# A change to a kernel

A Trainium2 kernel in raw Bass. Each change is traced through the code before it is run; then its result is given, and at the end why.

## The inputs

From the reference program:

~~~python
D_MODEL = 1024
BATCH = 1
SEQ = 1024
DEPTH = 1
DEC_BATCH = 8
DEC_SEQ = 4
PAST_LEN = 8192
PAGE_SIZE = 128
D_CONV = D_MODEL
CONV_W = 3
N_HEADS = 4
DK = D_MODEL // (2 * N_HEADS)
DV = D_MODEL // N_HEADS
D_QK = N_HEADS * DK
D_V = N_HEADS * DV
D_FF = 4 * D_MODEL
CHUNK = 128
GATE_CAP = 15.0
EPS = 1e-6
IN_SIZES = (D_CONV, D_CONV, D_CONV, D_QK, D_QK, D_V, D_V, N_HEADS, N_HEADS, D_MODEL, D_MODEL)
N_IN = 3 * D_CONV + 2 * D_QK + 2 * D_V + 2 * N_HEADS + 2 * D_MODEL
kernel_name = "hybrid_conv_mlstm_adaln_decode_step"
_drawn_inputs = setup_inputs
def setup_inputs(seed: int = 0) -> dict:
    key = jax.random.key(seed)
    ks = jax.random.split(key, 24)
    nrm = jax.random.normal
    f = jnp.float32
    b_gate = jnp.concatenate([0.5 * nrm(ks[0], (DEPTH, N_HEADS), f),
                              4.0 + 0.5 * nrm(ks[1], (DEPTH, N_HEADS), f)], axis=-1)
    return {
        "x_prompt": nrm(ks[2], (BATCH, SEQ, D_MODEL), f),
        "x_sample": nrm(ks[3], (DEC_BATCH, DEC_SEQ, D_MODEL), f),
        "state_conv": nrm(ks[4], (DEPTH, DEC_BATCH, CONV_W - 1, D_CONV), f),
        "state_C": 0.1 * nrm(ks[5], (DEPTH, DEC_BATCH, N_HEADS, DK, DV), f),
        "state_n": 0.1 * nrm(ks[6], (DEPTH, DEC_BATCH, N_HEADS, DK), f),
        "state_m": nrm(ks[7], (DEPTH, DEC_BATCH, N_HEADS), f),
        "c_prompt": nrm(ks[8], (BATCH, D_MODEL), f),
        "c_sample": nrm(ks[9], (DEC_BATCH, D_MODEL), f),
        "w_ada": 0.5 * D_MODEL ** -0.5 * nrm(ks[10], (DEPTH, D_MODEL, 6 * D_MODEL), f),
        "b_ada": 0.1 * nrm(ks[11], (DEPTH, 6 * D_MODEL), f),
        "g_norm1": 1.0 + 0.05 * nrm(ks[12], (DEPTH, D_MODEL), f),
        "g_norm2": 1.0 + 0.05 * nrm(ks[13], (DEPTH, D_MODEL), f),
        "w_in": D_MODEL ** -0.5 * nrm(ks[14], (DEPTH, D_MODEL, N_IN), f),
        "b_gate": b_gate,
        "conv_w": CONV_W ** -0.5 * nrm(ks[15], (DEPTH, CONV_W, D_CONV), f),
        "conv_b": 0.02 * nrm(ks[16], (DEPTH, D_CONV), f),
        "hn_g": 1.0 + 0.05 * nrm(ks[17], (DEPTH, D_V), f),
        "w_out": D_MODEL ** -0.5 * nrm(ks[18], (DEPTH, D_MODEL, D_MODEL), f),
        "w_up": D_MODEL ** -0.5 * nrm(ks[19], (DEPTH, D_MODEL, D_FF), f),
        "w_down": D_FF ** -0.5 * nrm(ks[20], (DEPTH, D_FF, D_MODEL), f),
        "g_final": 1.0 + 0.05 * nrm(ks[21], (D_MODEL,), f),
    }
def setup_inputs(seed=0):
    import zlib
    import numpy as np
    out = dict(_drawn_inputs(seed))
    spreads = {}
    factors = {'conv_b': 8.0, 'hn_g': 8.0, 'g_norm2': 2.9}
    for name, (base, spread) in spreads.items():
        noise = np.random.default_rng([zlib.crc32(name.encode()), seed]).standard_normal(out[name].shape)
        drawn = base * np.exp(spread * noise) if base else spread * noise
        out[name] = __import__('jax').numpy.asarray(drawn.astype(out[name].dtype))
    for name, factor in factors.items():
        out[name] = (out[name] * factor).astype(out[name].dtype)
    return out
~~~

## The kernel

This version passes the check below. Parts that the changes do not touch are left out, as marked.

~~~python
from contextlib import ExitStack
import concourse.bass as bass
from concourse import mybir
from concourse.alu_op_type import AluOpType as ALU
F32 = mybir.dt.float32
F32R = mybir.dt.float32r
ACT = mybir.ActivationFunctionType
P = 128
D = 1024
KT = D // P
TP = 1024
SB, ST = 8, 4
NS = SB * ST
T = TP + NS
BLK = T // 3
LP = TP - 2 * BLK
H, DK, DV = 4, 128, 256
L = 128
NC = TP // L
FF = 4 * D
FT = FF // P // 8
EPS = 1e-6
CAP = 15.0
KSCALE = DK ** -0.5
# ... lines 25 to 33 stand in the diff
Y_GROUPS = [(b * BLK + g, n) for b in range(3) for g, n in GROUPS]
POOL_H2 = [(1, k) for k in range(KT)] + [(2, k) for k in range(KT // 2, KT)]
H2_DVE = [(b, k) for b in range(3) for k in range(KT) if (b, k) not in POOL_H2]
class Count:
    def __init__(self, eng, sem):
        self.eng, self.sem, self.base, self.n = eng, sem, 0, 0
    def mark(self, ins):
        ins.then_inc(self.sem, 1)
        self.n += 1
        return self.base + self.n
    def wait(self, value):
        self.eng.wait_ge(self.sem, value)
    def link(self, ins):
        self.wait(self.mark(ins))
    def turn(self, base, i, per):
        self.base, self.n = base + i * per, 0
def layer_kernel(nc, I, O):
    ctx = ExitStack()
    early, startup, gates, mixer, mlstm, outp, mlp, final = (ExitStack() for _ in range(8))
    def sb(name, shape, dt=F32, scope=ctx):
        return scope.enter_context(nc.sbuf_tensor(name, shape, dt))
    def sem(name):
        return ctx.enter_context(nc.semaphore(name))
# ... lines 57 to 62 left out
    A = sb("A", [P, KT, T])
    raw = sb("raw", [P, 2, 1024])
# ... lines 65 to 68 left out
    MOD = sb("MOD", [P, 48, NB])
    S1 = sb("S1", [P, KT, NB])
    S2 = sb("S2", [P, KT, NB])
    PC = sb("PC", [P, PROWS])
# ... lines 73 to 77 left out
    NT_ = sb("NT_", [P, NS])
    SCV = sb("SCV", [P, KT, 16])
    NCV = sb("NCV", [P, KT, 18])
    ss = sb("ss", [P, 9])
    rs = sb("rs", [P, 9])
    epsc = sb("epsc", [P, 1])
    cS = sb("cS", [P, KT, P], F32R, scope=early)
    cT = sb("cT", [P, KT, NB], scope=early)
    GW = sb("GW", [P, KT, P], F32R, scope=early)
    wg = sb("wg", [P, KT, 2 * H], scope=early)
    M0s = sb("M0s", [H, SB], scope=early)
    MP = sb("MP", [H, NC], scope=early)
    PM = sb("PM", [H, 1], scope=early)
    SMo = sb("SMo", [H, SB], scope=early)
# ... lines 92 to 98 stand in the diff
    alo = sb("alo", [P, 2, 1024], F32R, scope=gates)
    zr = sb("zr", [P, 2, T], scope=gates)
    GT = sb("GT", [36, T], scope=gates)
# ... lines 102 to 152 left out
    Y = sb("Y", [P, 2, D], scope=mlp)
    R = sb("R", [P, 3, T], scope=mlp)
    YS = sb("YS", [P, KT, NS], scope=mlp)
    GF = sb("GF", [P, D], scope=mlp)
    mlp.close()
    RSTD = Y[:].rearrange("p a n -> p (a n)")[:, 0:T]
# ... lines 159 to 173 stand in the diff
    fin1_mm fin1_copy st_out so_evac sg_evac merged split_hi xs_in0 xs_in1 xtr_done xtr_copy x2_done sq_done rms_sqrt
    h2_t h2_tp h2_hi h2_lo hs_t hs_hi hs_lo sqa_done rms_mm rms_diag rstd_mm rstd_done as_done relu_done rr_done act_hi act_lo down_done down_free y_mm y_sq y_std y_done y_out0 y_out1 gf_in dve_step act_step
# ... lines 176 to 182 stand in the diff
    y_out = [s["y_out0"], s["y_out1"]]
    z_out = [s["z_out0"], s["z_out1"]]
    acc_done = [s[f"acc_done{b}"] for b in range(3)]
    acc_free = [s[f"acc_free{b}"] for b in range(3)]
    w_in = I["w_in"].rearrange("l (k p) n -> (l p) k n", p=P)
    w_out = I["w_out"].rearrange("l (k p) n -> (l p) k n", p=P)
    w_up = I["w_up"].rearrange("l (k p) n -> (l p) k n", p=P)
    w_down = I["w_down"].rearrange("l (k p) n -> (l p) k n", p=P)
    w_ada = I["w_ada"].rearrange("l (k p) n -> (l p) k n", p=P)
    x_p = I["x_prompt"].rearrange("a (b p) n -> p (a b) n", p=P)
# ... lines 193 to 195 left out
    ADA0 = [0, 2, 1, 3]
# ... lines 197 to 199 left out
    def y_rows(r, n):
        return Y[0:n, r % 2, :] if r < 8 else R[0:n, 2, 0:D]
    block = ctx.enter_context(nc.Block())
    @block.sync
    def _(sp):
        def tile(t, slot, src):
            if not (isinstance(t, int) and t < 2):
                sp.wait_ge(s["lo_done"], t - 1)
            k = src.shape[1]
# ... lines 209 to 238 stand in the diff
            sp.dma_start(araw[:, slot, :].rearrange("p (k n) -> p k n", k=2),
                         w_ada[:, 2 * q:2 * q + 2, bass.ds(c0, 512)]).then_inc(araw_in[slot], 16)
        atile(0, 0, 0, 2048)
        atile(1, 1, 1, 2048)
        def phase1(h, first_next=None):
            cols = [WV + 256 * h, WV + P + 256 * h, WQ + P + P * h, WK + P + P * h]
            for k in range(4):
                t = T1_ + 4 * h + k
                for x in range(2):
                    a = 2 * k + x + 2
                    if isinstance(h, int) and h == H - 1 and a >= 8:
                        continue
                    atile(8 * h + a, x, a % 4, 2048 + 1024 * h + 512 * (a // 4))
                if isinstance(h, int) and h == H - 1 and k >= 2:
                    tile(t + 2, k % 2, w_in[:, :, [XC, CG][k - 2]:][:, :, 0:P])
                else:
                    tile(t + 2, k % 2, w_in[:, :, bass.ds(cols[k], P)])
# ... lines 256 to 259 left out
        def stage(c):
            if isinstance(c, int) and c == 0:
                sp.wait_ge(z_out[0], 32 * 2 * H)
                sp.wait_ge(z_out[1], 32 * 2 * H)
                sp.wait_ge(s["r_out"], 32)
                sp.wait_ge(s["cols_mm"], 1)
                sp.wait_ge(s["a_used"], 32)
# ... lines 267 to 316 left out
        def load_xs(n, slot):
            sp.dma_start(xs[:, slot, 0:8, :], x_p[:, :, bass.ds(n * P, P)]).then_inc(xs_in[slot], 16)
            sp.dma_start(xs[0:NS, slot, 8, :], x_s[:, bass.ds(n * P, P)]).then_inc(xs_in[slot], 16)
# ... lines 320 to 342 left out
        sp.dma_start(GF[:], I["g_final"].rearrange("(o n) -> o n", o=1).broadcast_to([P, D])).then_inc(s["gf_in"], 16)
# ... lines 344 to 388 left out
            pool.tensor_tensor(HB[:, 6 + i % 3, 0:a1 - a0], AS[:, k, a0:a1], RSTD[:, a0:a1], ALU.mult) \
                .then_inc(s["h2_tp"], 1)
    POOL_STEPS = 11
# ... lines 392 to 431 stand in the diff
            if not (isinstance(a, int) and a < 2):
# ... lines 433 to 438 stand in the diff
        def phase1(h):
            last = isinstance(h, int) and h == H - 1
            for k in range(4):
                t, slot = T1_ + 4 * h + k, k % 2
                if not (last and k == 3):
                    for x in range(2):
                        ahi_(8 * h + 2 * k + 2 + x, x)
                if not (isinstance(h, int) and h == 0 and k < 2):
                    act.wait_ge(z_out[slot], 64 * h + 32 * (k // 2))
                for b, (a0, a1) in enumerate(BLOCKS):
                    act.wait_ge(acc_done[b], P1_ + 4 * h + k + 1)
                    if b < 2:
                        act.activation(zr[:, slot, a0:a1], PB[:, b, 0:BLK], ACT.Copy).then_inc(acc_free[b], 1)
                    else:
                        act.activation(zr[:, slot, a0:TP], PB[:, b, 0:LP], ACT.Copy)
                        act.activation(zr[:, slot, TP:T].rearrange("p (u b t) -> p b u t", u=2, t=ST),
                                       PB[:, b, LP:BLK].rearrange("p (b u t) -> p b u t", u=2, t=ST),
                                       ACT.Copy).then_inc(acc_free[b], 1)
                hi(t + 2, slot)
                act.wait_ge(acc_free[2], P1_ + 4 * h + k + 1)
                act.dma_start(zp_d[bass.ds(4 * h + k, 1)].rearrange("o p n -> (o p) n"), zr[:, slot, 0:TP]) \
                   .then_inc(z_out[slot], 16)
                act.dma_start(zs_d.rearrange("(u h) k p n -> k h p u n", u=2)[k, bass.ds(h, 1)]
                              .rearrange("o p u n -> (o p) u n"),
                              zr[:, slot, TP:T].rearrange("p (u n) -> p u n", u=2)).then_inc(z_out[slot], 16)
        def gate_acts():
            act.wait_ge(s["gate_sum"], 1)
            own.link(act.activation(TH[:], GT[:], ACT.Tanh, bias=bg15[:, 0:1], scale=1.0 / CAP))
            own.link(act.activation(GT[32:36, :], TH[32:36, :], ACT.Exp, scale=-CAP))
            act.activation(GT[32:36, :], GT[32:36, :], ACT.Ln, bias=1.0).then_inc(s["gate_act"], 1)
# ... lines 469 to 472 left out
        act.wait_ge(s["gate_rows"], 1)
        act.dma_start(rp_d, RR[:, 0:TP]).then_inc(s["r_out"], 16)
        act.dma_start(rs_d.rearrange("(u h) n -> h u n", u=2), RR[:, TP:T].rearrange("h (u n) -> h u n", u=2)) \
           .then_inc(s["r_out"], 16)
        act.dma_start(O["p_m"].rearrange("l b h -> h (l b)"), PM[:], allow_slow_non_contiguous=True).then_inc(s["m_out"], 16)
        act.dma_start(O["s_m"].rearrange("l b h -> h (l b)"), SMo[:], allow_slow_non_contiguous=True).then_inc(s["m_out"], 16)
        phase1(3)
        act.wait_ge(s["cols_mm"], 1)
# ... lines 481 to 487 left out
        act.activation(COLS[:, :, MR], cs[:, :, MR], ACT.Exp, scale=-1.0).then_inc(s["cols_done"], 1)
        act.wait_ge(z_out[0], 32 * 2 * H)
        act.wait_ge(z_out[1], 32 * 2 * H)
        act.wait_ge(s["r_out"], 32)
        act.wait_ge(s["m_out"], 32)
        def phase2(c):
            first = isinstance(c, int) and c == 0
# ... lines 495 to 508 left out
            for b, (a0, a1) in enumerate(BLOCKS):
                act.wait_ge(acc_done[b], P2_ + 4 * c + 1)
                ins = act.activation(G1[:, a0:a1], PB[:, b, 0:BLK], ACT.Copy)
                ins.then_inc(acc_free[b], 1)
# ... lines 513 to 517 left out
            act.activation(HTU[:], M[0:16, 4, 0:DV], ACT.Square, accum_out=sc1[:, 0:1]).then_inc(s["ss_done"], 1)
# ... lines 519 to 525 left out
            for b, (a0, a1) in enumerate(BLOCKS):
                act.wait_ge(acc_done[b], P2_ + 4 * c + 4)
                ins = act.activation(U[:, a0:a1], PB[:, b, 0:BLK], ACT.Sigmoid)
                ins.then_inc(acc_free[b], 1)
# ... lines 530 to 539 left out
        def phase3(j):
            first = isinstance(j, int) and j == 0
            act.wait_ge(s["a_done"] if first else s["merged"], NC if first else j)
            for k, buf in enumerate((G1, U)):
                for b, (a0, a1) in enumerate(BLOCKS):
                    act.wait_ge(acc_done[b], P3_ + 2 * j + k + 1)
                    act.activation(buf[:, a0:a1], PB[:, b, 0:BLK], ACT.Sigmoid).then_inc(acc_free[b], 1)
# ... lines 547 to 552 left out
        for k in range(KT):
            act.wait_ge(s["merged"], k + 1)
            if k == 0:
                act.wait_ge(acc_done[2], P4_)
            act.activation(XH[:, k, :], A[:, k, :], ACT.Copy).then_inc(s["split_hi"], 1)
        hi(T4_ + 1, 1)
        def phase4(i):
            for x in range(2):
# ... lines 561 to 563 left out
                if not (isinstance(i, int) and n == 0):
                    act.wait_ge(acc_free[2], P4_ + n)
                act.activation(xT[:, 0:TP], M[:, 0:2, :].rearrange("p a n -> p (a n)"), ACT.Copy)
                act.activation(xT[:, TP:T], M[:, 2, 0:NS], ACT.Copy).then_inc(s["xtr_copy"], 1)
                if not last:
                    act.wait_ge(acc_free[2], P4_ + n + 1)
# ... lines 570 to 576 left out
        def square(b):
            a0, a1 = BLOCKS[b]
            act.wait_ge(acc_free[b], P4_ + KT)
            act.wait_ge(s["sqa_done"], KT - 1)
            act.activation(SQ[:, a0:a1], A[:, KT - 1, a0:a1], ACT.Square).then_inc(s["sq_done"], 1)
# ... lines 582 to 588 left out
        def rstd(b):
# ... lines 590 to 593 left out
            act.activation(RSTD[:, a0:a1], M[:, b, 0:BLK], ACT.Copy).then_inc(s["rstd_done"], 1)
        def h2_hi(b, k):
            a0, a1 = BLOCKS[b][0], min(BLOCKS[b][1], TP)
            if (b, k) in POOL_H2:
                i = POOL_H2.index((b, k))
                act.wait_ge(s["h2_tp"], i + 1)
                src = HB[:, 6 + i % 3, 0:a1 - a0]
            else:
                i = H2_DVE.index((b, k))
                act.wait_ge(s["h2_t"], i + 1)
                src = HB[:, i % 6, 0:a1 - a0]
            act.activation(XH[:, k, a0:a1], src, ACT.Identity, bias=MOD[:, 24 + k, 0:1]).then_inc(s["h2_hi"], 1)
# ... lines 606 to 629 left out
        def phase5(f, last=False):
            for m in range(FT):
                if not (isinstance(f, int) and f == 0 and m == 0):
                    act.wait_ge(s["act_lo"], FT * f + m)
                for b, (a0, a1) in enumerate(BLOCKS):
                    act.wait_ge(acc_done[b], P5_ + 12 * f + m + 1)
                    act.activation(R[:, 0, a0:a1], PB[:, b, 0:BLK], ACT.Relu).then_inc(acc_free[b], 1)
# ... lines 637 to 639 left out
            if last:
                act.wait_ge(acc_done[2], P5_ + 12 * f + FT)
                for d in (2, 3):
                    t = T5_ + 8 * f + 4 + d
                    act.wait_ge(raw_in[d % 2], 8 * (t - d % 2) + 16)
                    act.activation(XH[:, d - 2, 0:1024], raw[:, d % 2, :], ACT.Copy).then_inc(s["hi_done"], 1)
# ... lines 646 to 652 left out
        for r, (_, n) in enumerate(Y_GROUPS):
            act.wait_ge(s["y_mm"], r + 1)
            act.activation(R[0:n, r % 2, 0:D], y_psum(r, n), ACT.Square, accum_out=ss[0:n, r:r + 1]).then_inc(s["y_sq"], 1)
            act.wait_ge(s["y_sq"], r + 1)
            act.activation(rs[0:n, r:r + 1], ss[0:n, r:r + 1], ACT.Sqrt, bias=epsc[0:n, 0:1], scale=1.0 / D) \
               .then_inc(s["y_std"], 1)
    @block.tensor
    def _(pe):
        def turn(dst, src):
# ... lines 662 to 686 stand in the diff
            for x in range(4):
                ins = turn(PB[:, 2, 64 * q + 16 * x:64 * q + 16 * x + NB], AROW[0:NB, P * x:P * x + P])
            ins.then_inc(s["rowt_done"], 1)
        def xturn(b):
            n = P if b < 8 else NS
            pe.wait_ge(s["xn_done"], b + 1)
            if b >= 2:
                pe.wait_ge(s["xt_free"], b - 1)
            dst = M if b % 2 == 0 else PB
            for k in range(KT):
# ... lines 697 to 726 stand in the diff
                                start=(k == 0 and j == 0), stop=(k == n_k - 1 and j == 2))
            return ins
        def product(p, slot, xh, xl, n_k, w_stride, w_off, before=None):
            for b, (a0, a1) in enumerate(BLOCKS):
                pe.wait_ge(acc_free[b], p)
                for k in range(n_k):
                    if before is not None:
                        before(b, k)
                    ins = k_tile(b, whi[:, slot], wlo[:, slot], w_stride * k + w_off, xh, xl, k, n_k, a0, a1)
# ... lines 736 to 742 stand in the diff
                    ins = k_tile(b, whi[:, slot], wlo[:, slot], w_stride * k, xh, xl, k, n_k, a0, a1)
                    if k == n_k - 1:
                        ins.then_inc(acc_done[b], 1)
        def wide(t, p, slot, ready=None, before=None):
            pe.wait_ge(s["lo_done"], t + 1)
            if ready is None:
# ... lines 749 to 774 stand in the diff
            for kind, row in ((GM, GMR), (WS, WSR), (MR, MRR)):
                j = (c * 3 + kind) * H
                turn(M[:, 0, j:j + H], row[:, c * L:(c + 1) * L])
        for kind, row in ((GM, GMR), (WS, WSR), (MR, MRR)):
            for u in range(2):
                ins = turn(M[0:16, 1, 8 * kind + H * u:8 * kind + H * u + H], row[:, TP + 16 * u:TP + 16 * u + 16])
        ins.then_inc(s["cols_mm"], 1)
        def phase2(c):
            first = isinstance(c, int) and c == 0
            pe.wait_ge(s["z_in"], 16 * c + 16)
            pe.wait_ge(s["zu_in"], 16 * c + 16)
            if first:
                pe.wait_ge(s["cols_done"], 1)
                pe.wait_ge(s["mod_done"], 12)
# ... lines 789 to 803 left out
            turn(M[0:16, 4, 384:512], ZU[:, 1, :]).then_inc(s["upre_done"], 1)
# ... lines 805 to 847 left out
        turn(M[0:H, 3, 0:P], CA[:, :, DV]).then_inc(s["fin1_mm"], 1)
# ... lines 849 to 853 left out
        def phase4(i):
            for x in range(2):
# ... lines 856 to 863 left out
                turn(M[:, 2, 0:NS], xs[0:NS, x, 8, :]).then_inc(s["xtr_done"], 1)
# ... lines 865 to 914 left out
        def last_down(f, act_ready):
            def part(b, n, k):
# ... lines 917 to 931 left out
            for b in range(3):
                for n in range(KT):
# ... lines 934 to 936 left out
                    if q == 0:
                        for x in range(3):
                            pe.wait_ge(acc_free[x], P5_ + 12 * f + FT)
# ... lines 940 to 946 left out
                        for x in range(3):
                            part(0, x, FT - 1).then_inc(s["down_done"], 1)
# ... lines 949 to 966 left out
    def _(dve):
        own = Count(dve, s["dve_step"])
        link, mark = own.link, own.mark
        def stt(out, in0, scalar, in1, op0, op1):
            return dve.scalar_tensor_tensor(out=out, in0=in0, scalar=scalar, in1=in1, op0=op0, op1=op1)
        def lo(t, slot):
            dve.wait_ge(s["hi_done"], t + 1)
            dve.tensor_tensor(wlo[:, slot, :], raw[:, slot, :], whi[:, slot, :].bitcast(F32), ALU.subtract) \
               .then_inc(s["lo_done"], 1)
        def alo_(a, slot):
            dve.wait_ge(s["ahi_done"], a + 1)
            dve.tensor_tensor(alo[:, slot, :], araw[:, slot, :], ahi[:, slot, :].bitcast(F32), ALU.subtract) \
               .then_inc(s["alo_done"], 1)
        dve.memset(epsc[:], EPS)
        dve.memset(bg15[:], 0.0).then_inc(s["sm_done"], 1)
        dve.memset(cS[:].bitcast(F32), 0.0)
        dve.memset(GW[:].bitcast(F32), 0.0)
# ... lines 984 to 1011 stand in the diff
                              PC[:, BAR + j:BAR + j + 4].rearrange("p (x o) -> p x o", o=1).to_broadcast([P, 4, NB]), ALU.add) \
               .then_inc(s["mod_done"], 1)
        def xnorm(g):
            dve.wait_ge(s["xrt_done"], g + 1)
            if g < 2:
                link(dve.reciprocal(rs[:, 3 * g:3 * g + 3], rs[:, 3 * g:3 * g + 3]))
            else:
                link(dve.reciprocal(rs[:, 6:8], rs[:, 6:8]))
                link(dve.reciprocal(rs[0:NS, 8:9], rs[0:NS, 8:9]))
# ... lines 1021 to 1054 stand in the diff
        def phase1(h):
            last = isinstance(h, int) and h == H - 1
            for k in range(4):
                if not (last and k == 3):
                    for x in range(2):
                        alo_(8 * h + 2 * k + 2 + x, x)
                q = 4 + 2 * h + k // 2
                if k % 2 == 1:
                    dve.wait_ge(s["a_used"], 8 * h + 4 * (k // 2) + 4)
                    dve.wait_ge(s["rowt_done"], q)
                    dve.tensor_copy(AROW[:], M[:, 4, :]).then_inc(s["arow_done"], 1)
                    lo(T1_ + 4 * h + k + 2, k % 2)
                    dve.wait_ge(s["rowt_done"], q + 1)
                    ps = M[:, 3, :].rearrange("p (x c) -> p x c", c=P)
                    dst = MOD[:, bass.ds(4 * q, 4), :]
                    link(dve.tensor_tensor(dst, ps[:, :, 0:NB],
                                           PC[:, bass.ds(BAR + 4 * q, 4)].rearrange("p (x o) -> p x o", o=1).to_broadcast([P, 4, NB]),
                                           ALU.add))
                    dve.tensor_tensor(dst, ps[:, :, 32:32 + NB], dst, ALU.add).then_inc(s["mod_done"], 1)
# ... lines 1074 to 1084 stand in the diff
        def chunks(ap):
            return ap[:, 0:TP].rearrange("p (c n) -> p c n", n=L)
        def steps(ap):
            return ap[:, TP:T].rearrange("p (b t) -> p b t", t=ST)
# ... lines 1089 to 1094 left out
        def gate_cumsum():
            dve.wait_ge(s["gate_act"], 1)
# ... lines 1097 to 1105 left out
        def gate_max():
# ... lines 1107 to 1129 left out
            dve.tensor_tensor(units(MRR), nat(MU), nat(NB0), sub).then_inc(s["gate_rows"], 1)
# ... lines 1131 to 1137 left out
        dve.wait_ge(s["mod_done"], 12)
        link(stt(S2[:], MOD[:, 32:40, :], 1.0, PC[:, G2R:G2R + 8].rearrange("p (x o) -> p x o", o=1).to_broadcast([P, KT, NB]),
                 ALU.add, ALU.mult))
        dve.wait_ge(s["cols_done"], 1)
        dve.wait_ge(z_out[0], 32 * 2 * H)
        dve.wait_ge(z_out[1], 32 * 2 * H)
        dve.wait_ge(s["r_out"], 32)
        dve.wait_ge(s["a_used"], 32)
# ... lines 1146 to 1153 left out
        def phase2(c, last=False):
            own.turn(base2, c, PER2)
            first = isinstance(c, int) and c == 0
# ... lines 1157 to 1161 left out
            stt(EU[:], RU[0:16, :], cols[:, GM:GM + 1], CMS[:], ALU.add, ALU.min).then_inc(s["ex_done"], 1)
# ... lines 1163 to 1167 left out
            own.wait(own.base + own.n)
# ... lines 1169 to 1176 left out
            stt(EU[:], M[0:16, 4, 0:16], KSCALE, EU[:], ALU.mult, ALU.mult).then_inc(s["p_done"], 1)
# ... lines 1178 to 1207 left out
            for b, (a0, a1) in enumerate(BLOCKS):
                dve.wait_ge(acc_done[b], P2_ + 4 * c + 2)
                if b == 0:
                    dve.wait_ge(acc_free[2], P2_ + 4 * c + 1)
                if b < 2:
                    dve.tensor_tensor(U[:, 2 + a0:2 + a1], PB[:, b, 0:BLK], G1[:, a0:a1], ALU.mult).then_inc(acc_free[b], 1)
                else:
                    dve.tensor_tensor(U[:, 2 + a0:2 + TP], PB[:, b, 0:LP], G1[:, a0:TP], ALU.mult)
                    dve.tensor_tensor(us[:, :, 2:6], PB[:, b, LP:BLK].rearrange("p (b t) -> p b t", t=ST),
                                      G1[:, TP:T].rearrange("p (b t) -> p b t", t=ST), ALU.mult).then_inc(acc_free[b], 1)
# ... lines 1218 to 1232 left out
            stt(g1s, us[:, :, 2:6], cw(2), g1s, ALU.mult, ALU.add).then_inc(s["conv_done"], 1)
# ... lines 1234 to 1238 left out
            stt(CU[:, 0, :], CU[:, 0, :], DECU[:, 0:1], M[:, 4, 0:DV + 1], ALU.mult, ALU.add).then_inc(s["ucup0_upd"], 1)
            dve.wait_ge(s["conv_done"], c + 1)
            for b, (a0, a1) in enumerate(BLOCKS):
                dve.wait_ge(acc_done[b], P2_ + 4 * c + 3)
# ... lines 1243 to 1477 left out
def kernel(**inputs):
# ... lines 1479 to 1482 left out
    arrays, I, O = {}, {}, {}
    for name in _INS:
        a = np.ascontiguousarray(inputs[name])
        arrays[f"in_{name}"] = a
        I[name] = nc.dram_tensor(f"in_{name}", a.shape, F32, kind="ExternalInput").ap()
    for name, shape in _OUTS.items():
        O[name] = nc.dram_tensor(f"out_{name}", shape, F32, kind="ExternalOutput").ap()
# ... lines 1490 to 1492 left out
~~~

## The check

Each version is built for the chip and then run in the instruction-level simulator with its race detector on. The run must end, and the outputs must be finite and agree with the reference within bounds. A version can fail by a data race, a semaphore race, a deadlock, NaN or inf, wrong values, a read of memory that it has not written, or a refusal by the build. The simulator fills memory that was never written with NaN and refuses most reads of bytes that still belong to an earlier tile. The race detector takes semaphore waits and drains, with what follows from them, as order. Queue order serves between TensorE's matmuls and transposes, except in the row-tile case below; on another engine it does not order a compute instruction's write after an earlier compute instruction's read, whatever the distance. It also counts as data races, when nothing orders them, two engines on one PSUM bank and 32-partition quadrant, reads included; two matmuls from different row tiles of one tiling mode into one bank and quadrant; and two Pool instructions in which different Q7 cores both read or both write the same 16 partitions, the cores being counted from each operand's start partition. A wait on an engine's compute instruction covers its earlier compute instructions. Most reads of SBUF or PSUM bytes last written under another tensor's name are refused, padding included.

## Change 1, to the kernel above

~~~diff
--- before.py
+++ after.py
@@ -25,9 +25,10 @@
 NB = 1 + SB
 XC, BG, CG, WQ, WK, WV, WO, WGATE, GA, GB = 0, 1024, 2048, 3072, 3584, 4096, 5120, 6144, 6152, 7176
 T1_, T2_, T3_, T4_, T5_ = 0, 16, 48, 64, 72
-P1_, P2_, P3_, P4_, P5_ = 1, 17, 49, 65, 73
+P1_, P2_, P3_, P4_, P5_ = 0, 16, 48, 64, 72
 NT = 136
 G1R, G2R, CBR, CWR, HNR, BAR, PROWS = 0, 8, 16, 24, 48, 56, 104
+RING0 = 7
 GM, WS, MR = range(3)
 BLOCKS = [(0, BLK), (BLK, 2 * BLK), (2 * BLK, T)]
 GROUPS = [(g, min(P, BLK - g)) for g in range(0, BLK, P)]
@@ -92,7 +93,8 @@
     bg15 = sb("bg15", [36, 1], scope=early)
     AROW = sb("AROW", [P, 512], scope=early)
     xin = sb("xin", [P, 9, D], scope=startup)
-    araw0 = sb("araw0", [P, 8, 1024], scope=startup)
+    araw0 = sb("araw0", [P, RING0, 1024], scope=startup)
+    junk = sb("junk", [P, D], scope=startup)
     startup.close()
     araw = sb("araw", [P, 2, 1024], scope=gates)
     ahi = sb("ahi", [P, 2, 1024], F32R, scope=gates)
@@ -159,15 +161,15 @@
     HB = R[:].rearrange("p a (b n) -> p (a b) n", b=3)
     CR = A[:, 0, :]
     CG_ = A[:, 1, :]
-    PR = A[:, 2, 0:P]
-    SNR = A[:, 2, P:2 * P]
-    SCR = A[:, 3, :]
+    SCR = raw[:, 0, :]
+    PR = raw[:, 1, 0:P]
+    SNR = raw[:, 1, P:2 * P]
     PB = ctx.enter_context(nc.psum_tensor("PB", [P, 3, 512], F32))
     M = ctx.enter_context(nc.psum_tensor("M", [P, 5, 512], F32))
     names = """c_in p_in small_in raw0 raw1 hi_done lo_done acc_done0 acc_done1 acc_done2 acc_free0
     acc_free1 acc_free2 ada0_mm ada_done arow_done rowt_done mod_done xsq_done xrt_done xn_done xt_done
     xt_free pool_done csig_done ct_done ct_used gw_done sm_done h_hi h_lo hf_done
-    araw_in0 araw_in1 ahi_done alo_done a_used z_evac z_out0 z_out1 gate_sum gate_act gate_rows r_out cols_mm cols_done
+    araw_in0 araw_in1 ahi_done alo_done a_used z_evac z_out0 z_out1 gate_mm gate_sum gate_act gate_rows r_out cols_mm cols_done
     m_out z_in zu_in rb_in cu_in cu_out qk_done kt_done vt_done upre_done num_done unum_done cup_done ucup0_done
     ucup1_done ht_done uht_done ib_exp e_exp vt_copy vtu_copy ss_done std_done ex_done qi_done cn_done p_done kw_done
     var_done ht_ready c_upd ucup0_upd ucup1_upd hm_done xc_evac conv_done sig_done a_done
@@ -176,7 +178,7 @@
     x2n_done ys_done merged_lo""".split()
     s = {n: sem(n) for n in names}
     xr = [sem(f"x_in{b}") for b in range(9)]
-    ar0 = [sem(f"ada_in{b}") for b in range(8)]
+    ar0 = [sem(f"ada_in{b}") for b in range(RING0)]
     raw_in = [s["raw0"], s["raw1"]]
     araw_in = [s["araw_in0"], s["araw_in1"]]
     xs_in = [s["xs_in0"], s["xs_in1"]]
@@ -209,30 +211,57 @@
             sp.dma_start(raw[:, slot, :].rearrange("p (k n) -> p k n", k=k), src).then_inc(raw_in[slot], 16)
         sp.dma_start(CR[0:1, 0:D], I["c_prompt"]).then_inc(s["c_in"], 16)
         sp.dma_start(CR[1:NB, 0:D], I["c_sample"]).then_inc(s["c_in"], 16)
-        for name, r0, n in (("g_norm1", G1R, 8), ("g_norm2", G2R, 8), ("conv_b", CBR, 8), ("hn_g", HNR, 8),
-                            ("b_ada", BAR, 48)):
-            sp.dma_start(PR[r0:r0 + n, :], I[name].rearrange("l (r p) -> (l r) p", p=P)).then_inc(s["p_in"], 16)
-        sp.dma_start(PR[CWR:CWR + 24, :], I["conv_w"].rearrange("l w (r p) -> (l w r) p", p=P)).then_inc(s["p_in"], 16)
-        def ada0(n):
-            if n >= 8:
-                sp.wait_ge(s["ada0_mm"], n - 7)
-            c = ADA0[n // 4] * 512
-            k = n % 4 * 2
-            sp.dma_start(araw0[:, n % 8, :].rearrange("p (k n) -> p k n", k=2),
-                         w_ada[:, k:k + 2, c:c + 512]).then_inc(ar0[n % 8], 16)
-        for n in range(8):
-            ada0(n)
-        for b in range(9):
+        params = [(I[name].rearrange("l (r p) -> (l r) p", p=P), r0, n) for name, r0, n in
+                  (("b_ada", BAR, 48), ("g_norm1", G1R, 8), ("g_norm2", G2R, 8), ("conv_b", CBR, 8), ("hn_g", HNR, 8))]
+        params.append((I["conv_w"].rearrange("l w (r p) -> (l w r) p", p=P), CWR, 24))
+        def param(i):
+            src, r0, n = params[i]
+            sp.dma_start(PR[r0:r0 + n, :], src).then_inc(s["p_in"], 16)
+        def load_x(b):
             if b < 8:
                 sp.dma_start(xin[:, b, :], x_p[:, b, :]).then_inc(xr[b], 16)
             else:
                 sp.dma_start(xin[0:NS, b, :], x_s).then_inc(xr[b], 16)
-        for n in range(8, 16):
+        def ada0(n):
+            if n >= RING0:
+                sp.wait_ge(s["ada0_mm"], n - RING0 + 1)
+            c = ADA0[n // 4] * 512
+            k = n % 4 * 2
+            sp.dma_start(araw0[:, n % RING0, :].rearrange("p (k n) -> p k n", k=2),
+                         w_ada[:, k:k + 2, c:c + 512]).then_inc(ar0[n % RING0], 16)
+        for b in range(3):
+            load_x(b)
+            param(2 * b)
+            param(2 * b + 1)
+        ada0(0)
+        sp.dma_start(SNR[0:NS, :], I["state_n"].rearrange("l b h d -> (l b h) d")).then_inc(s["p_in"], 16)
+        ada0(1)
+        sp.dma_start(SCR[0:16, 0:D], I["state_conv"].rearrange("l b w n -> (l b w) n")).then_inc(s["p_in"], 16)
+        ada0(2)
+        sp.dma_start(wg[:], w_in[:, :, WGATE:WGATE + 2 * H]).then_inc(s["small_in"], 16)
+        ada0(3)
+        sp.wait_ge(s["sm_done"], 1)
+        sp.dma_start(bg15[0:H, :], I["b_gate"][:, 0:H].rearrange("l h -> h l"), allow_slow_non_contiguous=True).then_inc(s["small_in"], 16)
+        load_x(3)
+        sp.dma_start(bg15[32:32 + H, :], I["b_gate"][:, H:2 * H].rearrange("l h -> h l"), allow_slow_non_contiguous=True).then_inc(s["small_in"], 16)
+        load_x(4)
+        sp.dma_start(M0s[:], I["state_m"].rearrange("l b h -> h (l b)"), allow_slow_non_contiguous=True).then_inc(s["small_in"], 16)
+        load_x(5)
+        for n in range(4, 7):
             ada0(n)
+        load_x(6)
+        ada0(7)
+        load_x(7)
+        load_x(8)
+        for n in range(8, 12):
+            ada0(n)
+        sp.wait_ge(s["ct_used"], 2)
         tile(0, 0, w_in[:, :, WQ:WQ + P])
+        for n in range(12, 16):
+            ada0(n)
         tile(1, 1, w_in[:, :, WK:WK + P])
         sp.wait_ge(s["ada0_mm"], 16)
-        sp.wait_ge(s["xn_done"], 9)
+        sp.wait_ge(s["xt_done"], 9)
         def atile(a, slot, q, c0):
             if not (isinstance(a, int) and a < 2):
                 sp.wait_ge(s["alo_done"], a - 1)
@@ -392,40 +421,40 @@
     @block.scalar
     def _(act):
         own = Count(act, s["act_step"])
-        act.dma_start(wg[:], w_in[:, :, WGATE:WGATE + 2 * H]).then_inc(s["small_in"], 16)
-        act.wait_ge(s["sm_done"], 1)
-        act.dma_start(bg15[0:H, :], I["b_gate"][:, 0:H].rearrange("l h -> h l"), allow_slow_non_contiguous=True).then_inc(s["small_in"], 16)
-        act.dma_start(bg15[32:32 + H, :], I["b_gate"][:, H:2 * H].rearrange("l h -> h l"), allow_slow_non_contiguous=True).then_inc(s["small_in"], 16)
-        act.dma_start(M0s[:], I["state_m"].rearrange("l b h -> h (l b)"), allow_slow_non_contiguous=True).then_inc(s["small_in"], 16)
-        act.dma_start(SNR[0:NS, :], I["state_n"].rearrange("l b h d -> (l b h) d")).then_inc(s["small_in"], 16)
-        act.dma_start(SCR[0:16, 0:D], I["state_conv"].rearrange("l b w n -> (l b w) n")).then_inc(s["small_in"], 16)
         act.wait_ge(s["c_in"], 32)
         act.activation(CG_[0:NB, 0:D], CR[0:NB, 0:D], ACT.Sigmoid).then_inc(s["csig_done"], 1)
-        for g in range(3):
+        def squares(g):
             for b in range(3 * g, 3 * g + 3):
                 n = P if b < 8 else NS
                 act.wait_ge(xr[b], 16)
-                own.link(act.activation(A[0:n, 4 + b % 4, 0:D], xin[0:n, b, :], ACT.Square, accum_out=ss[0:n, b:b + 1]))
+                own.link(act.activation(junk[0:n, :], xin[0:n, b, :], ACT.Square, accum_out=ss[0:n, b:b + 1]))
             if g < 2:
                 act.activation(rs[:, 3 * g:3 * g + 3], ss[:, 3 * g:3 * g + 3], ACT.Sqrt, bias=epsc[:, 0:1],
                                scale=1.0 / D).then_inc(s["xrt_done"], 1)
             else:
-                own.link(act.activation(rs[:, 6:8], ss[:, 6:8], ACT.Sqrt, bias=epsc[:, 0:1], scale=1.0 / D))
+                act.activation(rs[:, 6:8], ss[:, 6:8], ACT.Sqrt, bias=epsc[:, 0:1], scale=1.0 / D)
                 act.activation(rs[0:NS, 8:9], ss[0:NS, 8:9], ACT.Sqrt, bias=epsc[0:NS, 0:1],
                                scale=1.0 / D).then_inc(s["xrt_done"], 1)
-        act.wait_ge(s["ct_used"], 2)
-        for b in range(9):
+        def xt_evac(b):
             n = P if b < 8 else NS
             src = (M if b % 2 == 0 else PB)[:, 0:2, :].rearrange("p a (k n) -> p (a k) n", n=P)[:, :, 0:n]
             act.wait_ge(s["xt_done"], b + 1)
             act.activation(A[:, :, b * P:b * P + n], src, ACT.Copy).then_inc(s["xt_free"], 1)
-        for k in range(KT):
+        squares(0)
+        squares(1)
+        act.wait_ge(s["ct_used"], 1)
+        for b in range(6):
+            xt_evac(b)
+        squares(2)
+        for b in range(6, 9):
+            xt_evac(b)
+        def h_hi(k):
             act.wait_ge(s["hf_done"], k + 1)
             act.activation(XH[:, k, :], A[:, k, :], ACT.Copy).then_inc(s["h_hi"], 1)
         def hi(t, slot, free=None):
             act.wait_ge(raw_in[slot], 8 * (t - slot) + 16)
             if not (isinstance(t, int) and t < 2):
-                act.wait_ge(acc_done[2], t if free is None else free)
+                act.wait_ge(acc_done[2], t - 1 if free is None else free)
             act.activation(whi[:, slot, :], raw[:, slot, :], ACT.Copy).then_inc(s["hi_done"], 1)
         def ahi_(a, slot):
             act.wait_ge(araw_in[slot], 8 * (a - slot) + 16)
@@ -433,6 +462,8 @@
                 act.wait_ge(s["a_used"], a - 1)
             act.activation(ahi[:, slot, :], araw[:, slot, :], ACT.Copy).then_inc(s["ahi_done"], 1)
         hi(0, 0)
+        for k in range(KT):
+            h_hi(k)
         hi(1, 1)
         ahi_(0, 0)
         ahi_(1, 1)
@@ -662,25 +693,19 @@
             n = src.shape[0]
             return pe.transpose(dst, src, ident[0:n, 0:n])
         pe.wait_ge(s["pool_done"], 2)
-        pe.wait_ge(s["p_in"], 16 * 6)
-        turn(M[:, 2, 0:PROWS], PR[0:PROWS, :])
         pe.wait_ge(s["csig_done"], 2)
-        pe.wait_ge(s["small_in"], 16 * 6)
         for k in range(KT):
-            turn(M[:, 2, 128 + NB * k:128 + NB * (k + 1)], CG_[0:NB, k * P:(k + 1) * P])
-        turn(M[:, 2, 256:256 + NS], SNR[0:NS, :])
-        for k in range(KT):
-            ins = turn(M[:, 2, 288 + 16 * k:304 + 16 * k], SCR[0:16, k * P:(k + 1) * P])
+            ins = turn(M[:, 2, 128 + NB * k:128 + NB * (k + 1)], CG_[0:NB, k * P:(k + 1) * P])
         ins.then_inc(s["ct_done"], 1)
         pe.wait_ge(s["ct_used"], 1)
         def ada0(q):
             if q >= 2:
                 pe.wait_ge(s["arow_done"], q - 1)
             for n in range(4 * q, 4 * q + 4):
-                pe.wait_ge(ar0[n % 8], 16 * (n // 8 + 1))
+                pe.wait_ge(ar0[n % RING0], 16 * (n // RING0 + 1))
                 for x in range(2):
                     ins = pe.matmul(M[0:NB, 3 + q % 2, :], cT[:, n % 4 * 2 + x, :],
-                                    araw0[:, n % 8, 512 * x:512 * x + 512], start=(n % 4 + x == 0), stop=(n % 4 == 3 and x == 1))
+                                    araw0[:, n % RING0, 512 * x:512 * x + 512], start=(n % 4 + x == 0), stop=(n % 4 == 3 and x == 1))
                 ins.then_inc(s["ada0_mm"], 1)
         def rowt0(q):
             pe.wait_ge(s["arow_done"], q + 1)
@@ -697,30 +722,34 @@
                 ins = turn(dst[:, k // 4, P * (k % 4):P * (k % 4) + n], xin[0:n, b, k * P:(k + 1) * P])
             ins.then_inc(s["xt_done"], 1)
         ada0(0)
+        pe.wait_ge(s["p_in"], 16 * 8)
+        turn(M[:, 2, 0:PROWS], PR[0:PROWS, :])
+        turn(M[:, 2, 256:256 + NS], SNR[0:NS, :])
+        for k in range(KT):
+            ins = turn(M[:, 2, 288 + 16 * k:304 + 16 * k], SCR[0:16, k * P:(k + 1) * P])
+        ins.then_inc(s["ct_done"], 1)
+        for b in range(3):
+            xturn(b)
         rowt0(0)
         ada0(1)
-        rowt0(1)
-        for b in range(3):
-            xturn(b)
-        ada0(2)
-        rowt0(2)
         for b in range(3, 6):
             xturn(b)
+        rowt0(1)
+        ada0(2)
+        for b in range(6, 9):
+            xturn(b)
+        rowt0(2)
         ada0(3)
         rowt0(3)
-        for b in range(6, 9):
-            xturn(b)
-        pe.wait_ge(s["gw_done"], 1)
-        pe.wait_ge(s["xt_free"], 9)
-        pe.wait_ge(s["mod_done"], 4)
-        for k in range(KT):
-            pe.wait_ge(s["h_lo"], k + 1)
+        def gate_k(k):
+            if k == 0:
+                pe.wait_ge(s["gw_done"], 1)
             for b, (a0, a1) in enumerate(BLOCKS):
                 for part in (XH, XL):
-                    ins = pe.matmul(PB[:, b, 0:BLK], GW[:, k, :], part[:, k, a0:a1],
+                    ins = pe.matmul(M[:, b, 0:BLK], GW[:, k, :], part[:, k, a0:a1],
                                     start=(k == 0 and part is XH), stop=(k == KT - 1 and part is XL))
-                if k == KT - 1:
-                    ins.then_inc(acc_done[b], 1)
+            if k == KT - 1:
+                ins.then_inc(s["gate_mm"], 1)
         def k_tile(bank, wh, wl, w0, xh, xl, k, n_k, a0, a1):
             for j, (w, x) in enumerate(((wh, xh), (wh, xl), (wl, xh))):
                 ins = pe.matmul(PB[:, bank, 0:BLK], w[:, w0:w0 + P], x[:, k, a0:a1],
@@ -736,7 +765,8 @@
                 ins.then_inc(acc_done[b], 1)
         def first_product(p, slot, xh, xl, n_k, w_stride, ready):
             for b in range(3):
-                pe.wait_ge(acc_free[b], p)
+                if not (isinstance(p, int) and p == 0):
+                    pe.wait_ge(acc_free[b], p)
             for k in range(n_k):
                 ready(k)
                 for b, (a0, a1) in enumerate(BLOCKS):
@@ -749,26 +779,40 @@
                 product(p, slot, XH, XL, KT, P, 0, before)
             else:
                 first_product(p, slot, XH, XL, KT, P, ready)
+        def x_ready(k):
+            if k == 0:
+                pe.wait_ge(s["mod_done"], 4)
+                pe.wait_ge(s["xt_free"], 9)
+            pe.wait_ge(s["h_lo"], k + 1)
+            gate_k(k)
         def phase1(h):
+            first = isinstance(h, int) and h == 0
             for k in range(4):
-                for x in range(2):
-                    a = 2 * k + x
-                    pe.wait_ge(s["alo_done"], 8 * h + a + 1)
-                    if a % 4 == 0:
-                        pe.wait_ge(s["arow_done"], 4 + 2 * h + a // 4)
-                    for y in range(2):
-                        for w in (ahi, alo):
-                            ins = pe.matmul(M[:, 4, :], cS[:, 2 * (a % 4) + y, :], w[:, x, 512 * y:512 * y + 512],
-                                            start=(a % 4 == 0 and y == 0 and w is ahi), stop=(a % 4 == 3 and y == 1 and w is alo))
-                    ins.then_inc(s["a_used"], 1)
-                wide(T1_ + 4 * h + k, P1_ + 4 * h + k, k % 2)
-                if k % 2 == 1:
-                    pe.wait_ge(s["arow_done"], 4 + 2 * h + k // 2 + 1)
-                    pe.wait_ge(s["mod_done"], 4 + 2 * h + k // 2)
-                    for x in range(4):
-                        ins = turn(M[:, 3, P * x:P * x + P], AROW[:, P * x:P * x + P])
-                    ins.then_inc(s["rowt_done"], 1)
-        with pe.Fori(0, H) as h:
+                def modulation(b, j):
+                    if (b, j) == (1, 0):
+                        for x in range(2):
+                            a = 2 * k + x
+                            pe.wait_ge(s["alo_done"], 8 * h + a + 1)
+                            if a % 4 == 0:
+                                pe.wait_ge(s["arow_done"], 4 + 2 * h + a // 4)
+                            for y in range(2):
+                                for w in (ahi, alo):
+                                    ins = pe.matmul(M[:, 4, :], cS[:, 2 * (a % 4) + y, :], w[:, x, 512 * y:512 * y + 512],
+                                                    start=(a % 4 == 0 and y == 0 and w is ahi), stop=(a % 4 == 3 and y == 1 and w is alo))
+                            ins.then_inc(s["a_used"], 1)
+                    if (b, j) == (2, 4) and k % 2 == 1:
+                        pe.wait_ge(s["arow_done"], 4 + 2 * h + k // 2 + 1)
+                        pe.wait_ge(s["mod_done"], 4 + 2 * h + k // 2)
+                        for x in range(4):
+                            ins = turn(M[:, 3, P * x:P * x + P], AROW[:, P * x:P * x + P])
+                        ins.then_inc(s["rowt_done"], 1)
+                if first and k == 0:
+                    wide(T1_, P1_, 0, x_ready)
+                    modulation(1, 0)
+                else:
+                    wide(T1_ + 4 * h + k, P1_ + 4 * h + k, k % 2, before=modulation)
+        phase1(0)
+        with pe.Fori(1, H) as h:
             phase1(h)
         pe.wait_ge(s["gate_rows"], 1)
         for c in range(NC):
@@ -984,28 +1028,17 @@
         dve.wait_ge(s["csig_done"], 1)
         dve.tensor_tensor(CG_[0:NB, 0:D], CG_[0:NB, 0:D], CR[0:NB, 0:D], ALU.mult).then_inc(s["csig_done"], 1)
         dve.wait_ge(s["ct_done"], 1)
-        dve.tensor_copy(PC[:], M[:, 2, 0:PROWS])
         ct = M[:, 2, 128:128 + NB * KT].rearrange("p (k c) -> p k c", c=NB)
         dve.tensor_copy(cT[:], ct).then_inc(s["ct_used"], 1)
-        dve.tensor_copy(NT_[:], M[:, 2, 256:256 + NS])
-        dve.tensor_copy(SCV[:], M[:, 2, 288:416].rearrange("p (k c) -> p k c", c=16)).then_inc(s["ct_used"], 1)
-        dve.wait_ge(s["ct_used"], 2)
+        dve.wait_ge(s["ct_used"], 1)
         link(dve.tensor_copy(cS[:, :, 0:NB], cT[:]))
         dve.tensor_tensor(cS[:, :, 32:32 + NB], cT[:], cS[:, :, 0:NB].bitcast(F32), ALU.subtract)
-        dve.wait_ge(s["small_in"], 16 * 6)
-        for x in range(2):
-            mark(dve.tensor_copy(GW[:, :, 32 * x:32 * x + H], wg[:, :, H * x:H * x + H]))
-        own.wait(own.base + own.n)
-        for x in range(2):
-            ins = dve.tensor_tensor(GW[:, :, 64 + 32 * x:64 + 32 * x + H], wg[:, :, H * x:H * x + H],
-                                    GW[:, :, 32 * x:32 * x + H].bitcast(F32), ALU.subtract)
-        ins.then_inc(s["gw_done"], 1)
-        link(dve.tensor_scalar(bg15[:], bg15[:], 1.0 / CAP, None, ALU.mult))
         def arow0(q):
             dve.wait_ge(s["ada0_mm"], 4 * q + 4)
             if q >= 1:
                 dve.wait_ge(s["rowt_done"], q)
             dve.tensor_copy(AROW[0:NB, :], M[0:NB, 3 + q % 2, :]).then_inc(s["arow_done"], 1)
+        def mod0(q):
             dve.wait_ge(s["rowt_done"], q + 1)
             j = 4 * ADA0[q]
             dve.tensor_tensor(MOD[:, j:j + 4, :], PB[:, 2, 64 * q:64 * q + 64].rearrange("p (x c) -> p x c", c=16)[:, :, 0:NB],
@@ -1021,34 +1054,61 @@
             for b in range(3 * g, 3 * g + 3):
                 n = P if b < 8 else NS
                 dve.tensor_scalar(xin[0:n, b, :], xin[0:n, b, :], rs[0:n, b:b + 1], None, ALU.mult).then_inc(s["xn_done"], 1)
-        arow0(0)
-        arow0(1)
-        xnorm(0)
-        arow0(2)
-        xnorm(1)
-        arow0(3)
-        xnorm(2)
-        dve.wait_ge(s["mod_done"], 4)
-        link(stt(S1[:], MOD[:, 8:16, :], 1.0, PC[:, G1R:G1R + 8].rearrange("p (x o) -> p x o", o=1).to_broadcast([P, KT, NB]),
-                 ALU.add, ALU.mult))
-        dve.wait_ge(s["xt_free"], 9)
         def bc(ap, n=ST):
             return ap.rearrange("p k (b o) -> p k b o", o=1).to_broadcast([P, ap.shape[1], SB, n])
         xs_all = A[:, :, TP:T].rearrange("p k (b t) -> p k b t", t=ST)
-        for k0 in (0, 4):
-            link(dve.tensor_tensor(xs_all[:, k0:k0 + 4].rearrange("p k b t -> p k b t"), xs_all[:, k0:k0 + 4], bc(S1[:, k0:k0 + 4, 1:NB]), ALU.mult))
-        for k0 in (0, 4):
+        def modulate_samples(k0):
+            dve.wait_ge(s["mod_done"], 2 if k0 == 0 else 4)
+            link(stt(S1[:, k0:k0 + 4], MOD[:, 8 + k0:12 + k0, :], 1.0,
+                     PC[:, G1R + k0:G1R + k0 + 4].rearrange("p (x o) -> p x o", o=1).to_broadcast([P, 4, NB]), ALU.add, ALU.mult))
+            dve.wait_ge(s["xt_free"], 9)
+            link(dve.tensor_tensor(xs_all[:, k0:k0 + 4], xs_all[:, k0:k0 + 4], bc(S1[:, k0:k0 + 4, 1:NB]), ALU.mult))
             link(dve.tensor_tensor(xs_all[:, k0:k0 + 4], xs_all[:, k0:k0 + 4], bc(MOD[:, k0:k0 + 4, 1:NB]), ALU.add))
+        def hf(k):
+            dve.tensor_scalar(A[:, k, 0:TP], A[:, k, 0:TP], S1[:, k, 0:1], MOD[:, k, 0:1], ALU.mult, ALU.add) \
+               .then_inc(s["hf_done"], 1)
         def h_lo(k):
             dve.wait_ge(s["h_hi"], k + 1)
             dve.tensor_tensor(XL[:, k, :], A[:, k, :], XH[:, k, :].bitcast(F32), ALU.subtract).then_inc(s["h_lo"], 1)
-        for k in range(KT):
-            dve.tensor_scalar(A[:, k, 0:TP], A[:, k, 0:TP], S1[:, k, 0:1], MOD[:, k, 0:1], ALU.mult, ALU.add) \
-               .then_inc(s["hf_done"], 1)
-            if k >= 1:
-                h_lo(k - 1)
+        xnorm(0)
+        arow0(0)
+        dve.wait_ge(s["ct_done"], 2)
+        dve.tensor_copy(PC[:], M[:, 2, 0:PROWS])
+        dve.tensor_copy(NT_[:], M[:, 2, 256:256 + NS])
+        dve.tensor_copy(SCV[:], M[:, 2, 288:416].rearrange("p (k c) -> p k c", c=16)).then_inc(s["ct_used"], 1)
+        dve.wait_ge(s["ct_used"], 2)
+        mod0(0)
+        xnorm(1)
+        dve.wait_ge(s["small_in"], 16 * 4)
+        for x in range(2):
+            mark(dve.tensor_copy(GW[:, :, 32 * x:32 * x + H], wg[:, :, H * x:H * x + H]))
+        own.wait(own.base + own.n)
+        for x in range(2):
+            ins = dve.tensor_tensor(GW[:, :, 64 + 32 * x:64 + 32 * x + H], wg[:, :, H * x:H * x + H],
+                                    GW[:, :, 32 * x:32 * x + H].bitcast(F32), ALU.subtract)
+        ins.then_inc(s["gw_done"], 1)
+        link(dve.tensor_scalar(bg15[:], bg15[:], 1.0 / CAP, None, ALU.mult))
+        arow0(1)
+        mod0(1)
+        xnorm(2)
+        arow0(2)
+        lo(0, 0)
+        modulate_samples(0)
+        hf(0)
+        for k in range(1, 4):
+            hf(k)
+            h_lo(k - 1)
+            if k == 1:
+                mod0(2)
+        h_lo(3)
+        arow0(3)
+        mod0(3)
+        modulate_samples(4)
+        hf(4)
+        for k in range(5, KT):
+            hf(k)
+            h_lo(k - 1)
         h_lo(KT - 1)
-        lo(0, 0)
         lo(1, 1)
         alo_(0, 0)
         alo_(1, 1)
@@ -1074,11 +1134,10 @@
                 else:
                     lo(T1_ + 4 * h + k + 2, k % 2)
         def gate_sums():
+            dve.wait_ge(s["gate_mm"], 1)
             for b, (a0, a1) in enumerate(BLOCKS):
-                dve.wait_ge(acc_done[b], 1)
-                link(dve.tensor_copy(GT[:, a0:a1], PB[64:100, b, 0:BLK]))
-                dve.tensor_tensor(GT[:, a0:a1], PB[0:36, b, 0:BLK], GT[:, a0:a1], ALU.add).then_inc(acc_free[b], 1)
-            dve.wait_ge(acc_free[2], 1)
+                link(dve.tensor_copy(GT[:, a0:a1], M[64:100, b, 0:BLK]))
+                link(dve.tensor_tensor(GT[:, a0:a1], M[0:36, b, 0:BLK], GT[:, a0:a1], ALU.add))
             dve.memset(RMK[:], 1.0).then_inc(s["gate_sum"], 1)
             dve.wait_ge(s["gate_sum"], 1)
             link(dve.memset(RMK[:, 0:TP].rearrange("p (c n) -> p c n", n=L)[:, :, 0:1], 0.0))
~~~

### Trace

1. The diff, in order.
 - `P1_..P5_` drop by one; `RING0 = 7`.
 - `araw0` shrinks from 8 rows to 7, and `junk` [P, D] is added in `startup`.
 - `SCR`, `PR`, `SNR` move from `A` to `raw`; `gate_mm` is new; `ar0` has 7 semaphores.
 - SP takes over the small DMAs that ACT issued, reorders the loads, and replaces `xn_done` 9 by `xt_done` 9.
 - ACT loses its small DMAs and its `sm_done` wait. Squares go to `junk`, and evacuation is interleaved. `hi` now waits for `t - 1`.
 - PE splits the small transposes, interleaves `xturn`/`ada0`/`rowt0`, puts the gate product in `M` banks 0-2, and weaves modulation into the products.
 - DVE is reordered, `mod0` is split from `arow0`, and the gate sums read `M`.

2. Space. Old `araw0` is 8 x 4096 B per partition. New is 7 x 4096 plus `junk` 4096, the same 32768 B. No growth.

3. `raw` as staging. `PR` is `raw[:, 1, 0:P]`, with `PROWS` = 104 rows, filled by parameter rows 0-103 (8+8+8+24+8+48). `SNR` has 32 rows in columns 128:256, `SCR` 16 rows in slot 0. `p_in` receives 6 + 1 + 1 = 8 DMAs, matching `16 * 8`. `tile(0, 0, ...)` overwrites slot 0 only after `sp.wait_ge(s["ct_used"], 2)`, which follows `ct_done` 2, hence the transposes' reads. Closed.

4. Ring of 7. `ada0(7)` waits for `ada0_mm` 1, its slot's previous user being n = 0. `ada0(15)` waits for 9 (n = 8, slot 1). PE's wait for n = 7 is 32 on `ar0[0]`, and for n = 14 it is 48. Counts agree.

5. Removed waits on ACT. The deleted block held `act.wait_ge(s["sm_done"], 1)`, along with the small DMAs. DVE raises `sm_done` on `dve.memset(bg15[:], 0.0)`, immediately after `dve.memset(epsc[:], EPS)`. That wait therefore ordered both memsets before everything later on ACT. The bg15 DMAs moved to SP and SP waits for `sm_done` there. Which remaining ACT instructions needed it?

6. `squares(g)` ends with `ACT.Sqrt, bias=epsc[:, 0:1]`. For g = 0 the ACT stream is: wait `c_in` 32; sigmoid; wait `xr[0]` 16, square, self wait; `xr[1]`; `xr[2]`; then the square root reading `epsc`. Does any of those waits follow from DVE's memset?
 - `c_in` comes from SP's first two DMAs, issued with no wait before them.
 - `xr[0..2]` come from `for b in range(3): load_x(b)`, issued before `ada0(0)` and before `sp.wait_ge(s["sm_done"], 1)`. `ada0(0..3)` have no wait either since n < 7.
 - `own.link` waits on `act_step`, which ACT itself raises.
 The first wait that carries `sm_done` is `xr[3]`, since `load_x(3)` follows SP's wait. That is in `squares(1)`, after the first square root. The whole stretch from the block's start is printed, and `epsc` has no other printed writer.

7. Can something else order it? `csig_done` goes from ACT to DVE; ACT never waits for 2. `ct_used` 1 is waited for only after `squares(1)`. So the memset of `epsc` on DVE and the read on ACT for g = 0 have no semaphore chain. The engines run independent streams that synchronize only through semaphores, as the Trainium skill's architecture page says; the memset finishing early in time is not order for the detector.

8. Remaining places: `junk`. Each square is linked before the next, so ACT's rewrites are ordered; `MRR`, which reuses some of those bytes, is written on DVE after its wait for `xrt_done` 3, which follows the last square. Closed.

9. Startup order as a deadlock question. PE: `ada0(0)`, small transposes, `xturn` 0-2, `rowt0(0)`. `xturn(2)` needs `xt_free` 1, from ACT after `squares(1)`, which needs `xr[5]`; SP reaches `load_x(5)` with only `sm_done` before it. DVE: `xnorm(0)`, `arow0(0)`, `ct_done` 2, `mod0(0)` needing `rowt_done` 1: reachable. Later `lo(0, 0)` needs `hi_done` 1, which needs `xt_evac(8)` and tile 0; `xturn(8)` needs `xn_done` 9, raised earlier on DVE. `mod0(3)` needs `rowt0(3)`, which needs `arow0(3)` just before it. No cycle.

10. PSUM. `rowt0(q)` writes `PB` bank 2 while `mod0(q-1)` reads it: `rowt0(q)` waits for `arow_done` q + 1, and `arow0(q)` stands behind `mod0(q-1)` on DVE (for q = 3, `mod0(2)` at k == 1 precedes `arow0(3)`). Since a wait on an engine's compute instruction covers its earlier compute instructions, this is ordered. `gate_k(0)` enters `M` banks 0-2 after `xt_free` 9 and `mod_done` 4, which cover ACT's reads of banks 0-1 and DVE's copies from bank 2. Gate sums wait for `gate_mm`; modulation uses banks 3 and 4.

11. Renumbering. The first product leaves `acc_done` at 1; ACT waits for `P1_ + 0 + 1` = 1; `hi(2, 0)` waits for 1; product 1 waits for `acc_free` 1. At k = 1 the wait at (2, 4) for `arow_done` needs `a_used` 4, given at (1, 0) of the same product. Consistent.

12. Weighing. Space, ring, staging, counts, banks and startup order close. What stands is the lost `sm_done` edge: the first `Sqrt` on ACT reads `epsc` with nothing ordering DVE's write before it. It holds on every schedule, and early, so the detector should report a data race on `epsc`. The values themselves would probably be right, because the memset comes first on DVE while ACT first needs loads.

Verdict before the run: it fails with a data race (chance of passing: 4 in 100).

### Result

The version failed with a data race.

~~~text
RaceCondition: Single-core race (core 0)
READ(epsc) without proper synchronization with prior op WRITE(epsc) which is DVE instruction #1, but this READ is only synchronized with DVE instructions through #0.
Prior Instruction I-6336 : DVE Memset out=[dt.float32@epsc_set:[[1, 128], [1, 1]]] mode=Const constant=897988541 
Current Instruction I-665 : ACT Activation wait:S[act_step]>=3 out=[dt.float32@rs_set:[[9, 128], [1, 3]]] in=[dt.float32@ss_set:[[9, 128], [1, 3]], dt.float32@epsc_set:[[1, 128], [1, 1]], 0.0009765625, 0] func=ActivationFunctionType.Sqrt  update:S[xrt_done]++1
~~~

## Trying a fix

Steps 5 to 7 found this. The message's DVE instruction #1 is the `epsc` memset, and its ACT read is the first `Sqrt`, waiting for `act_step` 3. A repair needs `sm_done` 1 on ACT before `squares(0)`; the later `bg15` memset raises it, so it covers `epsc`.

~~~diff
--- before.py
+++ after.py
@@ -441,4 +441,5 @@
             act.wait_ge(s["xt_done"], b + 1)
             act.activation(A[:, :, b * P:b * P + n], src, ACT.Copy).then_inc(s["xt_free"], 1)
+        act.wait_ge(s["sm_done"], 1)
         squares(0)
         squares(1)
~~~

The wait orders DVE's `epsc` memset before all three groups of square roots. DVE issues both memsets before any wait, so no cycle arises, and no count or space changes. `bg15` needs nothing new: ACT's `Tanh` comes after `gate_sum`, and SP still waits before its loads. The remaining risk is a second fault in the large reordering, perhaps at a left-out line; the printed counts and bank handovers recount as consistent. Chance of passing: 84 in 100.

The patched version passed the check.

The run confirms that the restored edge was all the check still asked for; the patched version was not run on a chip. The patch cures the fault and keeps the reordering. It gives up a small overlap: the three squares of `squares(0)`, which do not read `epsc`, also wait for DVE's two memsets. A wait directly before the first `ACT.Sqrt` would spare them. The printed code shows no other place to mend.

## Why change 1 failed

The deciding rule comes from the check: a wait on an engine's compute instruction covers its earlier compute instructions, while being early in time is no order. Before the change, ACT's `act.wait_ge(s["sm_done"], 1)`, placed for the `bg15` loads, protected the `epsc` reads as well. On a chip the hazard is real, but the memset stands near the head of DVE's stream while ACT first needs loads and three squares, so a stale read is unlikely; not run.

The trace in hindsight. The trace's verdict was right. Steps 5 to 7 decided it, and they hold. Recounted: `p_in` gets 6 + 1 + 1 = 8 increments of 16; n = 7 and n = 14 in slot 0 need 32 and 48; `araw0` and `junk` take 28672 + 4096 = 32768 bytes per partition. The patched version adds one wait to the failing one, so its pass in the simulator bears out what steps 3, 4 and 8 to 11 concluded on `raw`, the ring, `junk`, the startup order, the banks and the renumbering.

To carry over. When a block of DMAs moves from one engine's queue to another, list the waits that leave with it, and check each later read on the old engine, constants such as an activation's bias included, for another wait that reaches the writer.
